# A change to a kernel

A Trainium2 kernel in Tile. Each change is traced through the code before it is run; then its result is given, and at the end why.

## The inputs

From the reference program:

~~~python
D_MODEL = 1024
BATCH = 1
SEQ = 512
DEPTH = 1
DEC_BATCH = 1
DEC_SEQ = 1024
PAST_LEN = 128
N_FOURIER_GROUPS = 4
FOURIER_GROUP_DIM = 128
FOURIER_WIDTH = N_FOURIER_GROUPS * FOURIER_GROUP_DIM
N_RET_HEADS = 8
RET_QK_DIM = 64
RET_V_DIM = 128
RET_QK_WIDTH = N_RET_HEADS * RET_QK_DIM
RET_V_WIDTH = N_RET_HEADS * RET_V_DIM
CHUNK = 128
ROPE_THETA = 10000.0
D_FF = 2816
CONV_WIDTH = 3
NORM_EPS = 1e-6
GN_EPS = 1e-5
IN_SPLITS = [FOURIER_WIDTH, RET_QK_WIDTH, RET_QK_WIDTH, RET_V_WIDTH, RET_V_WIDTH, D_MODEL, D_MODEL]
IN_WIDTH = sum(IN_SPLITS)
kernel_name = "hybrid_fnet_retention_convglu_encoder"
_drawn_inputs = setup_inputs
def setup_inputs(seed: int = 0) -> dict:
    key = jax.random.key(seed)
    ks = jax.random.split(key, 16)
    f32 = jnp.float32
    gamma0 = 1.0 - 2.0 ** (-5.0 - np.arange(N_RET_HEADS, dtype=np.float32))
    logit0 = jnp.asarray(np.log(gamma0 / (1.0 - gamma0)).astype(np.float32))
    decay_logit = logit0[None, None, :] + 0.05 * jax.random.normal(ks[7], (DEPTH, 2, N_RET_HEADS), f32)
    return {
        "x_prompt": jax.random.normal(ks[0], (BATCH, SEQ, D_MODEL), f32),
        "x_sample": jax.random.normal(ks[1], (DEC_BATCH, DEC_SEQ, D_MODEL), f32),
        "norm1_g": 1.0 + 0.02 * jax.random.normal(ks[2], (DEPTH, D_MODEL), f32),
        "w_in": jax.random.normal(ks[3], (DEPTH, D_MODEL, IN_WIDTH), f32) * D_MODEL ** -0.5,
        "w_four_proj": jax.random.normal(ks[4], (DEPTH, FOURIER_WIDTH, D_MODEL), f32) * FOURIER_WIDTH ** -0.5,
        "w_ret_proj": jax.random.normal(ks[5], (DEPTH, RET_V_WIDTH, D_MODEL), f32) * RET_V_WIDTH ** -0.5,
        "w_out": jax.random.normal(ks[6], (DEPTH, D_MODEL, D_MODEL), f32) * D_MODEL ** -0.5,
        "ret_decay_logit": decay_logit,
        "norm2_g": 1.0 + 0.02 * jax.random.normal(ks[8], (DEPTH, D_MODEL), f32),
        "w_up": jax.random.normal(ks[9], (DEPTH, D_MODEL, 2 * D_FF), f32) * D_MODEL ** -0.5,
        "conv_w": jax.random.normal(ks[10], (DEPTH, CONV_WIDTH, D_FF), f32) * CONV_WIDTH ** -0.5,
        "conv_b": 0.01 * jax.random.normal(ks[11], (DEPTH, D_FF), f32),
        "w_down": jax.random.normal(ks[12], (DEPTH, D_FF, D_MODEL), f32) * D_FF ** -0.5,
        "final_norm_g": 1.0 + 0.02 * jax.random.normal(ks[13], (D_MODEL,), f32),
    }
def setup_inputs(seed=0):
    import zlib
    import numpy as np
    out = dict(_drawn_inputs(seed))
    spreads = {}
    factors = {'norm1_g': 3.409, 'norm2_g': 4.077, 'conv_b': 23.395, 'final_norm_g': 7.509}
    for name, (base, spread) in spreads.items():
        noise = np.random.default_rng([zlib.crc32(name.encode()), seed]).standard_normal(out[name].shape)
        drawn = base * np.exp(spread * noise) if base else spread * noise
        out[name] = __import__('jax').numpy.asarray(drawn.astype(out[name].dtype))
    for name, factor in factors.items():
        out[name] = (out[name] * factor).astype(out[name].dtype)
    return out
~~~

## The kernel

This version passes the check below. Parts that the changes do not touch are left out, as marked.

~~~python
from contextlib import ExitStack
import numpy as np
import concourse.bass as bass
from concourse import mybir
F32 = mybir.dt.float32
F32R = mybir.dt.float32r
AF = mybir.ActivationFunctionType
ALU = mybir.AluOpType
PSUM = bass.MemoryType.PSUM
DRAM = bass.MemoryType.DRAM
P = 128
KD = 8
TC = 512
FF = 22
HEADS = 8
EPS = 1e-6
GN_EPS = 1e-5
LOG2E = 1.4426950408889634
SEQS = ((0, 4, 0, 1), (4, 8, 1, 2))
SL_F, SL_GA, SL_GRET, SL_QKV, SL_GB = 0, 4, 12, 20, 36
SL_RP, SL_WO, SL_DL = 44, 52, 60
N_SLABS = 62
DN_GROUPS = ((0, 2), (2, 5), (5, 8), (8, 11))
OPS = ("A11", "S1", "S2", "A12", "S3", "S4", "A22")
C_ID, C_CS, C_POS, C_SEL, C_END = 0, 128, 256, 260, 388
R_A1, R_A2, R_COS, R_SIN, R_END = 0, 128, 256, 512, 1024
V_G1, V_G2, V_GF, V_CW, V_CB, V_DL, V_END = 0, 8, 16, 24, 90, 112, 128
def emit(ctx, tc, x, wsl, wup, wdq, wd0, wfour, tab, cst, rcst, vec, out):
    nc = tc.nc
    const = ctx.enter_context(tc.tile_pool(name="const", bufs=1))
    dram = ctx.enter_context(tc.tile_pool(name="spill", bufs=1, space=DRAM))
    uctx, wctx = ExitStack(), ExitStack()
    upool = uctx.enter_context(tc.tile_pool(name="u", bufs=24))
    psp = ctx.enter_context(tc.tile_pool(name="ps", bufs=8, space=PSUM))
    def bank(cols=512):
        t = psp.tile([P, 512], F32, name="bank", tag="bank")
        return t if cols == 512 else t[:, :cols]
    cs = const.tile([P, C_END], F32, name="cs")
    vc = const.tile([P, V_END], F32, name="vc")
    ones = const.tile([P, 1], F32, name="ones")
    nc.gpsimd.memset(ones, 1.0)
    warm = const.tile([P, 1], F32, name="warm")
    nc.scalar.activation(warm, ones, AF.Identity)
    mhalf = const.tile([P, 8], F32, name="mhalf")
    nc.gpsimd.memset(mhalf, -0.5)
    two = const.tile([P, 1], F32, name="two")
    nc.gpsimd.memset(two, 2.0)
    ident = cs[:, C_ID:C_ID + P]
    nc.sync.dma_start(vc, vec)
    def spill(name):
        return dram.tile([P, TC], F32, name=name, tag=name)
# ... lines 52 to 55 left out
    def utile(kind, dtype=F32R):
        return upool.tile([P, TC], dtype, name=kind, tag=kind)
    def split(h, l, src):
        nc.scalar.copy(h, src)
        nc.vector.tensor_tensor(l, src, h.bitcast(F32), op=ALU.subtract)
    state = {"ww": (1152, 1032)}
    def tmp(name):
        pool, tag, bufs = state["tmp"]
        return pool.tile([P, TC], F32, name=name, tag=tag, bufs=bufs)
    def wtiles():
        wpool = state["w"]
        wide, cols = state["ww"]
        r = wpool.tile([P, wide], F32, name="wr", tag="wr", bufs=2)
        state["turn"] += 1
        pool, n = (state["wx"], 1) if state["wx"] and state["turn"] % 5 == 4 or state["turn"] < 0 else (wpool, 4)
        return (r, *(pool.tile([P, cols], F32R, name=x, tag=x, bufs=n) for x in ("wl", "wh")))
    def slab(src, cols=1024):
        r, l, h = wtiles()
        nc.sync.dma_start(r[:, :cols], src)
        split(h[:, :cols], l[:, :cols], r[:, :cols])
        return h, l
    def slab_piece(src, k, r, hl):
        if r is None:
            r, *lh = wtiles()
            hl = lh[::-1]
        c = slice(k * 256, (k + 1) * 256)
        nc.sync.dma_start(r[:, c], src[:, c])
        split(hl[0][:, c], hl[1][:, c], r[:, c])
        return r, hl
    def wslab(i):
        return slab(wsl[i])
    def mm3(o, lh, ll, rh, rl, first, last, go_on=False):
        nc.tensor.matmul(o, lh, rh, start=first, stop=False, skip_group_check=go_on)
        nc.tensor.matmul(o, ll, rh, start=False, stop=False, skip_group_check=go_on)
        nc.tensor.matmul(o, lh, rl, start=False, stop=last, skip_group_check=go_on)
    def proj_steps(ps, w, act):
        for k in range(KD):
            c = slice(k * P, (k + 1) * P)
            mm3(ps, w[0][:, c], w[1][:, c], act[0][k], act[1][k], k == 0, k == KD - 1)
            if k in (2, 5):
                yield
    def proj(w, act):
        ps = bank()
        for _ in proj_steps(ps, w, act):
            pass
        return ps
    def rstd_cols(acc, n=4):
        ps = bank(n)
        for c in range(n):
            nc.tensor.matmul(ps[:, c:c + 1], acc[:, c * P:(c + 1) * P], ones, start=True, stop=True)
        v = const.tile([P, 4], F32, name="nv", tag="nv", bufs=1)[:, :n]
        r = const.tile([P, 4], F32, name="nr", tag="nr", bufs=9)[:, :n]
        nc.vector.tensor_scalar(v, ps, 1.0 / 1024.0, EPS, op0=ALU.mult, op1=ALU.add)
        nc.gpsimd.tensor_tensor(r, v, mhalf[:, 0:n], op=ALU.pow)
        return r
    def rstd_rows(r, n=4):
        ps = bank()
        for c in range(n):
            nc.tensor.matmul(ps[:, c * P:(c + 1) * P], r[:, c:c + 1].broadcast_to([P, P]), ident,
                             start=True, stop=True)
        return ps
    class SumSq:
        def __init__(self, first=None, pool=False):
            self.acc, self.first, self.pool = None, first, pool
        def add(self, src, pool=False):
            sq = (self.first if self.acc is None and self.first is not None else tmp("sq"))[:, :src.shape[1]]
            if self.pool or pool:
                nc.gpsimd.tensor_tensor(sq, src, src, op=ALU.mult)
            else:
                nc.scalar.activation(sq, src, AF.Square)
            if self.acc is None:
                self.acc = sq
            else:
                (nc.gpsimd if self.pool else nc.vector).tensor_tensor(self.acc, self.acc, sq, op=ALU.add)
    state["w"] = wctx.enter_context(tc.tile_pool(name="w", bufs=4, reuse_waits="tile"))
    bctx = ExitStack()
    rc = bctx.enter_context(tc.tile_pool(name="rc", bufs=1, reuse_waits="tile"))
    state.update(wx=bctx.enter_context(tc.tile_pool(name="wx", bufs=1, reuse_waits="tile")), turn=-1)
    fctx = ExitStack()
    pqp = fctx.enter_context(tc.tile_pool(name="pq", bufs=1, side="right", reuse_waits="tile"))
    f1ctx = ExitStack()
    fp = f1ctx.enter_context(tc.tile_pool(name="f1", bufs=13, side="right", reuse_waits="tile"))
    state["tmp"] = fp, "f2", 13
    u = [None] * 3
    rcol, rrow = [None] * 3, [None] * 3
    class Prep:
        def __init__(self, t):
            self.t = t
            self.ss = SumSq(rc.tile([P, R_END], F32, name="rs", tag="rs")[:, :TC] if t == 0 else None, t == 2)
            self.xs = []
            u[t] = ([], [])
        def fetch(self):
            k = len(self.xs)
            if self.t == 1:
                xs = tmp("xs")
            else:
                xs = pqp.tile([P, 516], F32, name="xs", tag=f"pq1{k // 4}{k // 2 % 2}{'hl'[k % 2]}")[:, :TC]
            nc.sync.dma_start(xs, x[self.t, len(self.xs)])
            self.xs.append(xs)
        def scale(self):
            k = len(u[self.t][0])
            xs = self.xs[k]
            g = vc[:, V_G1 + k:V_G1 + k + 1]
            h, l = utile("uh"), utile("ul")
            nc.scalar.activation(h, xs, AF.Identity, scale=g)
            nc.vector.scalar_tensor_tensor(l, xs, g, h.bitcast(F32), op0=ALU.mult, op1=ALU.subtract)
            u[self.t][0].append(h)
            u[self.t][1].append(l)
        def square(self, k):
            self.ss.add(self.xs[k], self.t == 1 and k % 2 == 1)
            self.xs[k] = None
        def cols(self):
            rcol[self.t] = rstd_cols(self.ss.acc)
        def rows(self):
            ps = rstd_rows(rcol[self.t])
            rrow[self.t] = rc.tile([P, TC], F32, name=f"rrow{self.t}")
            nc.scalar.copy(rrow[self.t], ps)
    def f_slab(pr, kk):
        return wslab(SL_F + 2 * pr + kk)
    def f_mm(ps, g, t, k):
        c = slice((k % 4) * 256 + g % 2 * P, (k % 4) * 256 + (g % 2 + 1) * P)
        w = wf[g // 2][k // 4]
        mm3(ps, w[0][:, c], w[1][:, c], u[t][0][k], u[t][1][k], k == 0, k == KD - 1)
    ft = {}
    def f_evac(t, g, ps):
        ft[t, g] = fp.tile([P, TC], F32, name="ft", tag="f2")
        nc.scalar.copy(ft[t, g], ps)
    def f_proj(t, g):
        ps = bank()
        for k in range(KD):
            f_mm(ps, g, t, k)
        f_evac(t, g, ps)
    pq = {}
    z64 = [[fp.tile([P, n, 4], F32R, name=f"z64{i}{n}", bufs=1) for i in range(2)] for _, n, _, _ in SEQS]
    def channel_dft(si, pr):
        c0, ncs, t0, nt = SEQS[si]
        zt = []
        for c2 in range(ncs // 2):
            ps = bank()
            zh = fp.tile([P, 512], F32R, name="zh", tag="f2")
            zl = fp.tile([P, 512], F32R, name="zl", tag="f2")
            for j in range(2):
                c = 2 * c2 + j
                b = slice(j * 256, (j + 1) * 256)
                o = ps[:, b].rearrange("p (q g j) -> p q g j", q=2, g=2)
                for gi in range(2):
                    src = ft[t0 + c // 4, 2 * pr + gi]
                    nc.tensor.matmul(o[:, :, gi], src[:, (c % 4) * P:(c % 4 + 1) * P],
                                     cs[:, C_CS:C_CS + P], start=True, stop=True)
            for j in range(2):
                c = 2 * c2 + j
                b = slice(j * 256, (j + 1) * 256)
                r = rcol[t0 + c // 4][:, c % 4:c % 4 + 1]
                nc.scalar.activation(zh[:, b], ps[:, b], AF.Identity, scale=r)
                nc.vector.scalar_tensor_tensor(zl[:, b], ps[:, b], r, zh.bitcast(F32)[:, b],
                                               op0=ALU.mult, op1=ALU.subtract)
            for z, zz in ((zh, z64[si][0]), (zl, z64[si][1])):
                nc.vector.tensor_copy(zz[:, 2 * c2:2 * c2 + 2, 2 * pr:2 * pr + 2],
                                      z.bitcast(F32).rearrange("p (c q x) -> p c q x", c=2, q=2)[:, :, 1, 0:128:64])
            zt.append((zh, zl))
        return zt
    def sequence_dft(si, zts):
        c0, ncs, t0, nt = SEQS[si]
        spans = nt
        acc = {pr: [[bank(258) for _ in range(spans)] for _ in range(2)] for pr in zts}
        acc64 = [bank(258) for _ in range(spans)] if 1 in zts else []
        per = 4 // (2 * spans)
        for c in range(ncs):
            if c % per == 0:
                th, tl = slab(tab[si * 2 + c // per], 1032)
            b = (c % 2) * 256
            for pr, zt in zts.items():
                zh, zl = zt[c // 2]
                for q in range(2):
                    for s in range(spans):
                        col = ((c % per) * 2 * spans + q * spans + s) * 258
                        m = slice(b + q * P, b + (q + 1) * P)
                        args = (th[:, col:col + 258], tl[:, col:col + 258], c == 0, c == ncs - 1)
                        mm3(acc[pr][q][s], zh[:, m], zl[:, m], *args)
                        if q == 0 and pr == 1:
                            mm3(acc64[s][0:4], z64[si][0][:, c], z64[si][1][:, c], *args)
            yield
        w = spans * 258
        for pr in zts:
            for q in range(2):
                h, l = (pqp.tile([P, w], F32R, name=f"pq{x}", tag=f"pq{si}{pr}{q}{x}") for x in "hl")
                for s in range(spans):
                    m = slice(s * 258, (s + 1) * 258)
                    split(h[:, m], l[:, m], acc[pr][q][s])
                pq[si, pr, q] = h, l
        if not acc64:
            return
        m64 = fp.tile([P, 516], F32, name="m64", tag="m64", bufs=1)
        n64 = pqp.tile([P, w], F32R, name=f"n64{si}")
        for s in range(spans):
            nc.scalar.copy(m64[0:4, s * 258:(s + 1) * 258], acc64[s][0:4])
        for s in range(spans):
            m = slice(s * 258, (s + 1) * 258)
            ps = bank(258)
            nc.tensor.matmul(ps, cs[0:4, C_SEL:C_SEL + P], m64[0:4, m], start=True, stop=True)
            nc.scalar.copy(n64[:, m], ps)
            nc.vector.tensor_tensor(n64[32:64, m], ps[32:64], n64.bitcast(F32)[32:64, m], op=ALU.subtract)
        pq[si, 64] = n64
    def gate(pool, tag, ps, t, bufs=None):
        sg = pool.tile([P, TC], F32, name="sg", tag=tag, bufs=bufs)
        nc.vector.tensor_tensor(sg, ps, rrow[t], op=ALU.mult)
        nc.scalar.activation(sg, sg, AF.Sigmoid)
        return sg
    def gb_main(ns, pool, tag, bufs=None):
        for n in ns:
            wgb = wslab(SL_GB + n)
            for t in range(3):
                ps = bank()
                for _ in proj_steps(ps, wgb, u[t]):
                    yield
                sg = gate(pool, tag, ps, t, bufs)
                nc.scalar.dma_start(sb_d[n][t], sg)
                yield
    preps = [Prep(t) for t in range(3)]
    wf = [[None] * 2 for _ in range(2)]
    raw = [None] * 2
    for k in range(4):
        preps[0].fetch()
        for pr in range(2):
            raw[pr], wf[pr][0] = slab_piece(wsl[SL_F + 2 * pr], k, raw[pr], wf[pr][0])
        preps[0].scale()
    for kk in range(4):
        preps[0].fetch()
    for pr in range(2):
        wf[pr][1] = f_slab(pr, 1)
    state["turn"] = -N_SLABS
    for k in range(4):
        preps[0].scale()
    for k in range(KD):
        preps[1].fetch()
    nc.sync.dma_start(cs, cst)
    for k in range(KD):
        preps[0].square(k)
    fps = [bank() for _ in range(4)]
    for k in range(KD):
        for g in range(4):
            f_mm(fps[g], g, 0, k)
    preps[0].cols()
    for g in range(4):
        f_evac(0, g, fps[g])
    for k in range(KD):
        preps[1].scale()
        preps[1].square(k)
    def small(name, cols=16):
        return rc.tile([P, cols], F32, name=name)
    dl = vc[:, V_DL:V_DL + 16]
    a = const.tile([P, 16], F32, name="nv", tag="nv", bufs=1)
    e, z, z2, pl = (fp.tile([P, 16], F32, name=n, bufs=1) for n in ("de", "dz", "dz2", "dp"))
    nc.vector.scalar_tensor_tensor(a, dl, -1.0, dl, op0=ALU.mult, op1=ALU.max)
    nc.vector.tensor_scalar(a, a, -LOG2E, None, op0=ALU.mult)
    nc.gpsimd.tensor_tensor(e, two.broadcast_to([P, 16]), a, op=ALU.pow)
    for k in range(KD):
        preps[2].fetch()
    f_proj(1, 0)
    z00 = channel_dft(0, 0)
    f_proj(1, 1)
    z01 = channel_dft(0, 1)
    preps[1].cols()
    for k in range(KD):
        preps[2].scale()
    for i, _ in enumerate(sequence_dft(0, {0: z00, 1: z01})):
        preps[2].square(2 * i)
        preps[2].square(2 * i + 1)
    f_proj(2, 0)
    nc.vector.tensor_scalar(z, e, 2.0, None, op0=ALU.add)
    nc.vector.reciprocal(z2, z)
    nc.vector.tensor_tensor(z, e, z2, op=ALU.mult)
    nc.vector.tensor_tensor(z2, z, z, op=ALU.mult)
    nc.vector.tensor_scalar(pl, z2, 2.0 / 19.0, None, op0=ALU.mult)
    for m in (17, 15, 13, 11, 9, 7, 5, 3):
        nc.vector.scalar_tensor_tensor(pl, pl, 2.0 / m, z2, op0=ALU.add, op1=ALU.mult)
    nc.vector.scalar_tensor_tensor(pl, pl, 2.0, z, op0=ALU.add, op1=ALU.mult)
    nc.vector.tensor_scalar(z, dl, 0.0, None, op0=ALU.min)
    nc.vector.tensor_tensor(z, z, pl, op=ALU.subtract)
    f_proj(2, 1)
    preps[2].cols()
    l2 = const.tile([P, 16], F32, name="nv", tag="nv", bufs=1)
    nc.vector.tensor_scalar(l2, z, LOG2E, None, op0=ALU.mult)
    ex = rc.tile([P, 2, 2, 8], F32, name="ex")
    for which in range(2):
        for d in range(2):
            col = C_POS + 2 * which + d
            nc.vector.tensor_scalar(ex[:, which, d], l2[:, 8 * d:8 * d + 8], cs[:, col:col + 1],
                                    0.0 if which else -3.0, op0=ALU.mult, op1=ALU.add)
    qk_dec = rc.tile([P, 2, 2, 8], F32, name="qk_dec")
    gx = small("gx", 8)
    nc.vector.tensor_scalar(gx[0:64], l2[0:64, 0:8], 128.0, None, op0=ALU.mult)
    nc.vector.tensor_scalar(gx[64:128], l2[64:128, 8:16], 128.0, None, op0=ALU.mult)
    g128 = small("g128", 8)
    nc.gpsimd.tensor_tensor(g128, two.broadcast_to([P, 8]), gx, op=ALU.pow)
    nc.gpsimd.tensor_tensor(qk_dec.rearrange("p a b c -> p (a b c)"), two.broadcast_to([P, 32]),
                            ex.rearrange("p a b c -> p (a b c)"), op=ALU.pow)
    rs = rc.tile([P, R_END], F32, name="rs", tag="rs")
    nc.sync.dma_start(rs, rcst)
    decD, decT = {}, {}
    def decay_d(hp):
        D = rc.tile([P, 2, P], F32, name="D", tag="D", bufs=4)
        for i in range(2):
            h = 2 * hp + i
            nc.vector.tensor_scalar(D[:, i], rs[:, R_A1:R_A1 + P], l2[:, h:h + 1], None, op0=ALU.mult)
            nc.vector.scalar_tensor_tensor(D[:, i], rs[:, R_A2:R_A2 + P], l2[:, 8 + h:9 + h], D[:, i],
                                           op0=ALU.mult, op1=ALU.add)
        D = D.rearrange("p h n -> p (h n)")
        decD[hp] = D
        for q in range(4):
            m = slice(64 * q, 64 * (q + 1))
            nc.gpsimd.tensor_tensor(D[:, m], two.broadcast_to([P, 64]), D[:, m], op=ALU.pow)
    def decay_t(hp):
        TD = rc.tile([P, 2, P], F32, name="TD", tag="TD", bufs=2)
        ps = bank(256)
        for i in range(2):
            h = 2 * hp + i
            nc.vector.tensor_copy(TD[:, i].rearrange("p (d j) -> p d j", d=2),
                                  qk_dec[:, 0, :, h].unsqueeze(2).broadcast_to([P, 2, 64]))
            nc.tensor.transpose(ps[:, i * P:(i + 1) * P], TD[:, i], ident)
        decT[hp] = TD.rearrange("p h n -> p (h n)")
        nc.vector.tensor_copy(decT[hp], ps)
    z10 = channel_dft(1, 0)
    for hp in range(4):
        decay_d(hp)
    todo = [(t, g) for g in (2, 3) for t in (1, 2)]
    for i, _ in enumerate(sequence_dft(1, {0: z10})):
        if i % 2 == 0 and todo:
            f_proj(*todo.pop(0))
    state["turn"] = -1
    for q in preps:
        q.rows()
    z11 = channel_dft(1, 1)
    fill = gb_main(range(1), fp, "f2", 13)
    next(fill)
    for _ in sequence_dft(1, {1: z11}):
        next(fill, None)
    list(fill)
    f1ctx.close()
    f2ctx = ExitStack()
    f2 = f2ctx.enter_context(tc.tile_pool(name="f2", bufs=2, side="right", reuse_waits="tile"))
    for n in range(KD):
        ra, wl, wh = wtiles()
        rb = ra[:, 640:1152]
        nc.sync.dma_start(ra, wfour[n])
        nc.vector.tensor_tensor(ra[:, 0:256], ra[:, 0:256], rb[:, 0:256], op=ALU.add)
        nc.vector.tensor_tensor(ra[:, 256:512], ra[:, 256:512], rb[:, 256:512], op=ALU.subtract)
        split(wh[:, :640], wl[:, :640], ra[:, :640])
        nc.vector.tensor_copy(wh[64:96, 512:640], wl[64:96, 512:640])
        br = f2.tile([P, 3 * TC], F32, name="br", tag="br")
        for si, (c0, ncs, t0, nt) in enumerate(SEQS):
            S = nt * TC
            b = br[:, t0 * TC:t0 * TC + S]
            for s in range(nt):
                m = slice(s * 258, (s + 1) * 258)
                pe, po = bank(258), bank(258)
                for q, ps in ((1, po), (0, pe)):
                    for pr in range(2):
                        c = slice((2 * q + pr) * P, (2 * q + pr + 1) * P)
                        h, l = pq[si, pr, q]
                        mm3(ps, wh[:, c], wl[:, c], h[:, m], l[:, m], pr == 0, q == 1 and pr == 1)
                    if q == 0:
                        nc.tensor.matmul(ps, wh[:, 512:640], pq[si, 64][:, m], start=False, stop=True)
                ob = f2.tile([P, 258], F32, name="ob", tag="ob")
                nc.scalar.copy(ob, po)
                lo = s * 258
                hi = min(lo + 258, S // 2 + 1)
                nc.vector.tensor_tensor(b[:, lo:hi], pe[:, :hi - lo], ob[:, :hi - lo], op=ALU.add)
                rl, rh = max(lo, 1), min(hi, S // 2)
                nc.vector.tensor_tensor(b[:, S - rl:S - rh:-1], pe[:, rl - lo:rh - lo], ob[:, rl - lo:rh - lo],
                                        op=ALU.subtract)
        wga = wslab(SL_GA + n)
        for t in range(3):
            sg = gate(f2, "sga", proj(wga, u[t]), t)
            nc.vector.tensor_tensor(sg, sg, br[:, t * TC:(t + 1) * TC], op=ALU.mult)
            nc.sync.dma_start(ma_d[n][t], sg)
# ... lines 432 to 434 left out
    def drive(main):
        for _ in main:
            for sd in list(sides):
                if next(sd, sides) is sides:
                    sides.remove(sd)
    rctx = ExitStack()
    rp = rctx.enter_context(tc.tile_pool(name="ret", bufs=2, side="right", reuse_waits="tile"))
    qbds = []
    for i in range(2):
        qbd = rp.tile([P, 2, P], F32, name=f"qbd{i}", tag=f"qbd{i}", bufs=1)
        nc.gpsimd.memset(qbd, 0.0)
        qbds.append(qbd)
    turn = [0]
    class Seq:
        def __init__(self, hp, si):
            self.hp, self.si = hp, si
            self.S, self.qd, self.os = {}, {}, {}
            self.st = None
        def s_tile(self, c):
            if c not in self.S:
                self.S[c] = rp.tile([P, 256], F32, name="S", tag="S", bufs=8)
            return self.S[c]
    def ret_chunk(sq, c, ps):
        hp = sq.hp
        c0, ncs, t0, nt = SEQS[sq.si]
        S = sq.S
        pr = rp.tile([P, 512], F32, name="pr", tag="pr")
        nc.scalar.activation(pr, ps, AF.Identity, scale=rcol[t0 + c // 4][:, c % 4:c % 4 + 1])
        v = pr[:, 256:512]
        t1 = rp.tile([P, 4, 2, 32], F32, name="t1", tag="t1")
        t2 = rp.tile([P, 4, 2, 32], F32, name="t2", tag="t2", bufs=1)
        cos = rs[:, R_COS + 32 * c:R_COS + 32 * (c + 1)]
        sin = rs[:, R_SIN + 64 * c:R_SIN + 64 * (c + 1)].rearrange("p (s j) -> p s j", s=2)
        nc.vector.tensor_tensor(t1.rearrange("p a s j -> p (a s) j"),
                                pr[:, 0:256].rearrange("p (a j) -> p a j", j=32),
                                cos.unsqueeze(1).broadcast_to([P, 8, 32]), op=ALU.mult)
        nc.vector.tensor_tensor(t2, pr[:, 0:256].rearrange("p (a s j) -> p a s j", s=2, j=32)[:, :, ::-1, :],
                                sin.unsqueeze(1).broadcast_to([P, 4, 2, 32]), op=ALU.mult)
        r = rp.tile([P, 384], F32, name="r", tag="r")
        t1f, t2f = (q.rearrange("p a s j -> p a (s j)") for q in (t1, t2))
        nc.vector.tensor_tensor(r[:, 0:256].rearrange("p (h d j) -> p h d j", h=2, d=2),
                                t1f[:, 0:2].unsqueeze(2).broadcast_to([P, 2, 2, 64]),
                                t2f[:, 0:2].unsqueeze(2).broadcast_to([P, 2, 2, 64]), op=ALU.add)
        rk = r[:, 256:384].rearrange("p (h j) -> p h j", h=2)
        nc.vector.tensor_tensor(rk, t1f[:, 2:4], t2f[:, 2:4], op=ALU.add)
        kd = rp.tile([P, 2, 2, 64], F32, name="kd", tag="kd")
        nc.gpsimd.tensor_tensor(kd, rk.unsqueeze(2).broadcast_to([P, 2, 2, 64]),
                                qk_dec[:, 1, :, 2 * hp:2 * hp + 2].rearrange("p d h -> p h d")
                                .unsqueeze(3).broadcast_to([P, 2, 2, 64]), op=ALU.mult)
        yield
        yield
        tp = bank(384)
        for i in (2, 0, 1):
            nc.tensor.transpose(tp[:, i * P:(i + 1) * P], r[:, i * P:(i + 1) * P], ident)
        kT = rp.tile([P, P], F32, name="kT", tag="kT")
        nc.scalar.copy(kT, tp[:, 256:384])
        qbd = qbds[turn[0] % 2]
        turn[0] += 1
        nc.scalar.copy(qbd[0:64, 0], tp[0:64, 0:P])
        nc.vector.tensor_copy(qbd[64:128, 1], tp[64:128, P:2 * P])
        qd = sq.qd[c] = rp.tile([P, 256], F32, name="qd", tag="qd", bufs=9)
        nc.vector.tensor_tensor(qd, tp[:, 0:256], decT[hp], op=ALU.mult)
        yield
        sp = bank(256)
        nc.tensor.matmul(sp, kT, qbd.rearrange("p h n -> p (h n)"), start=True, stop=True)
        sT = rp.tile([P, 256], F32, name="sT", tag="sT")
        nc.vector.scalar_tensor_tensor(sT, sp, 0.125, decD[hp], op0=ALU.mult, op1=ALU.mult)
        yield
        kvp = bank()
        for i in range(2):
            m = slice(i * P, (i + 1) * P)
            nc.tensor.matmul(kvp[:, 256 + i * P:256 + (i + 1) * P], kd[:, i].rearrange("p d j -> p (d j)"),
                             v[:, m], start=True, stop=True)
        for i in range(2):
            m = slice(i * P, (i + 1) * P)
            nc.tensor.matmul(kvp[:, m], sT[:, m], v[:, m], start=True, stop=True)
        if c == 0:
            nc.gpsimd.memset(sq.s_tile(0)[0:64], 0.0)
        if c + 1 < ncs:
            nxt = sq.s_tile(c + 1)
            if c == 0:
                nc.scalar.copy(nxt[0:64], kvp[0:64, 256:512])
            else:
                for i in range(2):
                    m = slice(i * P, (i + 1) * P)
                    nc.vector.scalar_tensor_tensor(nxt[0:64, m], S[c][0:64, m],
                                                   g128[0:64, 2 * hp + i:2 * hp + i + 1],
                                                   kvp[0:64, 256 + i * P:256 + (i + 1) * P],
                                                   op0=ALU.mult, op1=ALU.add)
        else:
            nc.gpsimd.memset(S[c][64:128], 0.0)
        if c > 0:
            nc.scalar.copy(S[c - 1][64:128], kvp[64:128, 256:512])
        sq.os[c] = rp.tile([P, 256], F32, name="o", tag="o", bufs=12)
        nc.scalar.copy(sq.os[c], kvp[:, 0:256])
        if c == ncs - 1:
            sides.append(ret_states(sq))
    def ret_states(sq):
        hp = sq.hp
        c0, ncs, t0, nt = SEQS[sq.si]
        S, qd, os = sq.S, sq.qd, sq.os
        for c in range(ncs - 2, 0, -1):
            for i in range(2):
                m = slice(i * P, (i + 1) * P)
                nc.vector.scalar_tensor_tensor(S[c - 1][64:128, m], S[c][64:128, m],
                                               g128[64:128, 2 * hp + i:2 * hp + i + 1],
                                               S[c - 1][64:128, m], op0=ALU.mult, op1=ALU.add)
        yield
        for q in range(nt):
            st = rp.tile([P, 4, 2, 6], F32, name="st", tag="st")
            mv = rp.tile([P, 4, 2, 2], F32, name="mv", tag="mv")
            rr = rp.tile([P, 8], F32, name="rr", tag="rr")
# ... lines 547 to 567 left out
            yield
    def ret_store(sq, q, i, sg):
        t = SEQS[sq.si][2] + q
        ps = bank()
        for j in range(4):
            nc.tensor.transpose(ps[:, j * P:(j + 1) * P], sq.os[4 * q + j][:, i * P:(i + 1) * P], ident)
        nc.vector.tensor_tensor(sg, ps, sg, op=ALU.mult)
        nc.sync.dma_start(og_d[2 * sq.hp + i][t], sg)
    def ret_stores(todo):
        for args in todo:
            ret_store(*args)
            yield
    def ret_main():
        for hp in range(4):
# ... lines 582 to 601 left out
            for t in range(3):
                for i in range(2):
# ... lines 604 to 606 left out
                    g = rp.tile([P, TC], F32, name="g", tag="g")
                    sg = rp.tile([P, TC], F32, name="sg", tag="sg", bufs=4)
# ... lines 609 to 626 left out
    cp = cctx.enter_context(tc.tile_pool(name="mrg", bufs=5, side="right", reuse_waits="tile"))
    def og_split(t):
        gh, gl = [], []
        for k in range(KD):
            o = cp.tile([P, TC], F32, name="og", tag="st")
            l = cp.tile([P, TC], F32R, name="gl", tag="gl", bufs=KD)
            h = cp.tile([P, TC], F32R, name="gh", tag="gh", bufs=KD)
            nc.sync.dma_start(o, og_d[k][t])
            split(h, l, o)
            gh.append(h)
            gl.append(l)
        return gh, gl
# ... lines 639 to 645 left out
    def left(name, bufs=1, stack=ctx):
        return stack.enter_context(tc.tile_pool(name=name, bufs=bufs, reuse_waits="tile"))
    def right(name, bufs, stack):
        return stack.enter_context(tc.tile_pool(name=name, bufs=bufs, side="right", reuse_waits="tile"))
    state["wx"] = None
    rrp = left("rr")
    rr = [rrp.tile([P, TC], F32, name=f"rr{t}") for t in range(3)]
# ... lines 653 to 661 left out
    def optile(home):
        return home.tile([P, TC], F32R, name="op", tag="op")
    def op_split(i, src):
        l, h = optile(homes[i]), optile(homes[i])
        split(h, l, src)
        return h, l
    def norm2(t, ss):
        r = rstd_cols(ss.acc)
        yield
        ps = rstd_rows(r)
        nc.scalar.copy(rr[t], ps)
    uop = {name: [None] * 4 for name in OPS}
    def u_ops(k):
        a = {}
        for row, t in ((1, 1), (2, 2)):
            for c in range(2):
                kk = k + 4 * c
                v = xp.tile([P, TC], F32, name="xs", tag="xs")
# ... lines 680 to 697 left out
    def chain(*gens):
        for g in gens:
            yield from g
            yield
    def w_ops(src, w):
        raw = wp.tile([P, 2048], F32, name="wr", tag="wr", bufs=2)[:, :4 * w]
        nc.sync.dma_start(raw, src)
        b = raw.rearrange("p (b c) -> p b c", b=4)
        def hl(src, n):
            tag, bufs = ("w", 4) if n == 2 else ("w4", 1)
            l = wp.tile([P, n * 512], F32R, name=tag + "l", tag=tag + "l", bufs=bufs)[:, :n * w]
            h = wp.tile([P, n * 512], F32R, name=tag + "h", tag=tag + "h", bufs=bufs)[:, :n * w]
            split(h, l, src)
            return [(h[:, i * w:(i + 1) * w], l[:, i * w:(i + 1) * w]) for i in range(n)]
        b11, b21 = hl(raw[:, :2 * w], 2)
        ta = wp.tile([P, 1024], F32, name="wt", tag="wt", bufs=2)[:, :2 * w]
        nc.vector.tensor_tensor(ta.rearrange("p (b c) -> p b c", b=2), b[:, 2:4], b[:, 0:3:2], op=ALU.subtract)
        t1, t3 = hl(ta, 2)
        tb = wp.tile([P, 1024], F32, name="wt", tag="wt", bufs=2)[:, :2 * w]
# ... lines 717 to 720 left out
        return {"A11": b11, "A12": b21, "S4": b22, "A22": t4, "S1": t1, "S2": t2, "S3": t3}
    def product(ps, w, act, name, start=False):
        n = len(act[name])
        for k, (h, l) in enumerate(act[name]):
            c = slice(k * P, (k + 1) * P)
            wh, wl = w[name]
            mm3(ps, wh[:, c], wl[:, c], h, l, start and k == 0, k == n - 1, not start)
# ... lines 728 to 748 left out
    def tick():
        for it in list(late):
            if next(it, late) is late:
                late.remove(it)
    def quads(jobs):
        prev = None
        for prep, act, cols, sink, after in jobs:
# ... lines 756 to 770 left out
    for it, t in enumerate(order):
        mh, ml = [], []
        for n in range(KD):
            w = wslab(SL_RP + n)
            ps = proj(w, og)
            l = mp.tile([P, TC], F32R, name="ml", tag="ml")
            h = mp.tile([P, TC], F32R, name="mh", tag="mh")
            sb = cp.tile([P, TC], F32, name="sb", tag="st")
            ma = cp.tile([P, TC], F32, name="ma", tag="st")
# ... lines 780 to 796 left out
        ss = SumSq(rr[0] if t == 0 else None)
        for n in range(KD):
            w = wslab(SL_WO + n)
            ps = proj(w, (mh, ml))
            xr = xp.tile([P, TC], F32, name="xs", tag="xs")
# ... lines 802 to 809 left out
    for _ in pend or ():
# ... lines 811 to 813 left out
    for _ in u_ops(3):
        pass
    nctx.close()
    def dspill(name, cols):
        return dram.tile([P, cols], F32, name=name, tag=name)
    opd = []
    for p in range(FF // 2):
        first, second, s12, s34 = dspill(f"da{p}", TC), *(dspill(f"d{x}{p}", 2 * TC) for x in "bcd")
        opd.append({"A11": first, "A12": second[:, :TC], "A22": second[:, TC:], "S1": s12[:, :TC],
                    "S2": s12[:, TC:], "S3": s34[:, :TC], "S4": s34[:, TC:], "tiles": (first, second, s12, s34)})
    def conv_gelu(dp, j, g, n):
        cw = [vc[:, V_CW + 3 * j + i:V_CW + 3 * j + i + 1] for i in range(3)]
        hc = dp.tile([P, n], F32, name="hc", tag="hc")
        nc.scalar.activation(hc, g, AF.Identity, bias=vc[:, V_CB + j:V_CB + j + 1], scale=cw[1])
        nc.vector.scalar_tensor_tensor(hc[:, 1:], g[:, :n - 1], cw[0], hc[:, 1:], op0=ALU.mult, op1=ALU.add)
        nc.vector.scalar_tensor_tensor(hc[:, :n - 1], g[:, 1:], cw[2], hc[:, :n - 1], op0=ALU.mult, op1=ALU.add)
        nc.scalar.activation(hc, hc, AF.Gelu)
        return hc
    def up_job(dp, j, act, half, after):
        g = dp.tile([P, 2 * half], F32, name="g", tag="g", bufs=2)
        v = dp.tile([P, 2 * half], F32, name="v", tag="v")
        lo, hi = slice(0, half), slice(half, 2 * half)
# ... lines 836 to 849 left out
        def done():
            hc = conv_gelu(dp, j, g, 2 * half)
            nc.vector.tensor_tensor(hc, v, hc, op=ALU.mult)
            after(j, hc)
# ... lines 854 to 857 left out
    H = TC // 2
    LO, HI = slice(0, H), slice(H, TC)
    OPS0 = ("one", "s12h", "s12l", "x1h", "x1l", "s34h", "s34l")
    op0_d = [{name: dram.tile([P, TC], F32, name=f"o{name}{k}", tag=f"o{name}{k}") for name in OPS0}
             for k in range(4)]
    def op0_split(k, name, src):
        h, l = (xp0.tile([P, TC], F32R, name="hl", tag="hl", bufs=2) for _ in range(2))
        split(h, l, src)
        nc.sync.dma_start(op0_d[k][name + "h"], h.bitcast(F32))
        nc.sync.dma_start(op0_d[k][name + "l"], l.bitcast(F32))
    def ops0(k):
        xk = []
        for kk in (k, k + 4):
            v = xp0.tile([P, TC], F32, name="xk", tag="xk")
# ... lines 872 to 876 left out
        one = xp0.tile([P, TC], F32R, name="hl", tag="hl", bufs=2)
# ... lines 878 to 882 left out
        s = xp0.tile([P, TC], F32, name="xk", tag="xk")
# ... lines 884 to 894 left out
    def y_load(t, n):
        if (t, n) in early:
            tag = early[t, n]
            ys[t, n] = xp0.tile([P, TC], F32, name="y", tag=tag, bufs=3 if tag == "xk" else 2)
        elif (t, n) not in ys:
            ys[t, n] = yp.tile([P, TC], F32, name="y", tag="y", bufs=9)
        nc.sync.dma_start(ys[t, n], x2_d[n][t])
    held = []
    def spill_pair(j, a):
# ... lines 904 to 908 left out
        d = opd[j // 2]["tiles"]
        lo, hi = slice(0, TC), slice(TC, 2 * TC)
        nc.sync.dma_start(d[0], a0[:, lo])
        nc.sync.dma_start(d[1], a1)
        s12 = tp.tile([P, 2 * TC], F32, name="v", tag="v")
# ... lines 914 to 916 left out
        s34 = tp.tile([P, 2 * TC], F32, name="v", tag="v")
# ... lines 918 to 920 left out
    for j, _ in enumerate(quads([up_job(tp, j, uop, TC, spill_pair) for j in range(FF)])):
# ... lines 922 to 928 left out
    def final(home, t, m, ss, fast):
        pool, tag, bufs = home
        cols = m.stop - m.start
        for _ in range(2):
            yield
        r = rstd_cols(ss.acc, cols // P)
        for _ in range(2):
            yield
        ps = rstd_rows(r, cols // P)
        rw = pool.tile([P, TC], F32, name="fr", tag=tag, bufs=bufs)[:, :cols]
        nc.scalar.copy(rw, ps[:, :cols])
        for n in range(KD):
# ... lines 941 to 946 left out
            if not fast:
                yield
    def y_done(t, n, m, ss):
        y = ys[t, n][:, m]
        ss.add(y)
        nc.scalar.activation(y, y, AF.Identity, scale=vc[:, V_GF + n:V_GF + n + 1])
        if t:
            nc.sync.dma_start(x2_d[n][t], y)
    def final_rows(t, ss):
        for _ in range(2):
            yield
        r = rstd_cols(ss.acc)
        for _ in range(2):
            yield
        nc.scalar.copy(rr[t], rstd_rows(r))
    def final_late(t, n):
        y = opa.tile([P, TC], F32, name="fy", tag="op")
        nc.sync.dma_start(y, x2_d[n][t])
        nc.vector.tensor_tensor(y, y, rr[t], op=ALU.mult)
        nc.sync.dma_start(out[t, n], y)
    def down_job(gi, q, act, sums):
        p0, p1 = DN_GROUPS[gi]
        def sink(what, ps):
# ... lines 970 to 986 left out
    def act_ops(p):
        ops = {}
        for name in OPS:
            l, h = (optile(home) for home in pair_homes[p])
            nc.sync.dma_start(l.bitcast(F32), opd[p][name])
            nc.scalar.copy(h, l.bitcast(F32))
            nc.vector.tensor_tensor(l, l.bitcast(F32), h.bitcast(F32), op=ALU.subtract)
            ops[name] = h, l
        return ops
    uop0 = {name: [None] * 4 for name in OPS}
    def u_ops0():
        def get(k, name):
            o = optile(opa)
            nc.sync.dma_start(o.bitcast(F32), op0_d[k][name])
            return o
# ... lines 1002 to 1009 left out
    def down_jobs():
        sums = None
        for gi, (p0, p1) in enumerate(DN_GROUPS):
            pairs = [act_ops(p) for p in range(p0, p1)]
            act = {name: [o[name] for o in pairs] for name in OPS}
            if gi == len(DN_GROUPS) - 1:
                sums = {t: SumSq(yp.tile([P, TC], F32, name=f"acc{t}")) for t in (1, 2)}
# ... lines 1017 to 1024 left out
    for _ in quads(down_jobs()):
# ... lines 1026 to 1034 left out
    def keep(j, a):
        pool, tag, bufs = ap[0 if j < 11 else 1 if j < 20 else 2]
        l, h = (pool.tile([P, TC], F32R, name=x, tag=tag, bufs=bufs) for x in ("al", "ah"))
        split(h, l, a)
        acts[j] = h, l
    for j, _ in enumerate(quads([up_job(t0p, j, uop0, H, keep) for j in range(FF)])):
# ... lines 1041 to 1045 left out
    for n in range(KD):
        ys[0, n] = opa.tile([P, TC], F32, name="y", tag="op")
        nc.sync.dma_start(ys[0, n], x2_d[n][0])
    for n in range(KD):
        ps = bank()
# ... lines 1051 to 1060 left out
        ss = SumSq()
# ... lines 1062 to 1077 left out
    xs = np.concatenate([np.asarray(inputs["x_prompt"])[0], np.asarray(inputs["x_sample"])[0]], axis=0)
    x = f(xs.reshape(3, TC, KD, P).transpose(0, 2, 3, 1))
    def cols(w, n):
        return w[:, n * P:(n + 1) * P].reshape(KD, P, P).transpose(1, 0, 2).reshape(P, 1024)
# ... lines 1082 to 1088 left out
    for pr in range(2):
# ... lines 1090 to 1105 left out
    for gi, (p0, p1) in enumerate(DN_GROUPS):
        rows = w_dn[2 * P * p0:2 * P * p1].reshape(p1 - p0, 2, P, 2, 4, P)
# ... lines 1108 to 1113 left out
    rows = np.zeros((P, 1152 // P, 1024), np.float32)
    for pr in range(2):
        for gi in range(2):
# ... lines 1117 to 1127 left out
    tab = []
    for S, spans in ((512, 1), (1024, 2)):
# ... lines 1130 to 1133 left out
        per = 2 // spans
        both = both.reshape(S // (P * per), per, P, spans * 516).transpose(0, 2, 1, 3)
        tab.append(both.reshape(-1, P, 1032))
    tab = f(np.concatenate(tab))
# ... lines 1138 to 1165 left out
def kernel(**inputs):
# ... lines 1167 to 1171 left out
    args = [nc.dram_tensor(n, a.shape, F32, kind="ExternalInput").ap() for n, a in arrays]
    out = nc.dram_tensor("out", (3, KD, P, TC), F32, kind="ExternalOutput").ap()
# ... lines 1174 to 1179 left out
~~~

## The check

Each version is built for the chip and then run in the instruction-level simulator with its race detector on. The run must end, and the outputs must be finite and agree with the reference within bounds. A version can fail by a data race, a semaphore race, a deadlock, NaN or inf, wrong values, a read of memory that it has not written, or a refusal by the build. The simulator fills memory that was never written with NaN and refuses most reads of bytes that still belong to an earlier tile. Tile gives a tile its slot at its first write; tiles of one tag take their slots in the order in which the code first writes them, while other ready work may be reordered; a deadlock over slots is found when the kernel is built.

## Change 1, to the kernel above

~~~diff
--- before.py
+++ after.py
@@ -117,8 +117,11 @@
     class SumSq:
         def __init__(self, first=None, pool=False):
             self.acc, self.first, self.pool = None, first, pool
-        def add(self, src, pool=False):
-            sq = (self.first if self.acc is None and self.first is not None else tmp("sq"))[:, :src.shape[1]]
+        def add(self, src, pool=False, inplace=False):
+            if inplace:
+                sq = src
+            else:
+                sq = (self.first if self.acc is None and self.first is not None else tmp("sq"))[:, :src.shape[1]]
             if self.pool or pool:
                 nc.gpsimd.tensor_tensor(sq, src, src, op=ALU.mult)
             else:
@@ -162,7 +165,7 @@
             u[self.t][0].append(h)
             u[self.t][1].append(l)
         def square(self, k):
-            self.ss.add(self.xs[k], self.t == 1 and k % 2 == 1)
+            self.ss.add(self.xs[k], self.t == 1 and k % 2 == 1, self.t > 0)
             self.xs[k] = None
         def cols(self):
             rcol[self.t] = rstd_cols(self.ss.acc)
@@ -177,42 +180,62 @@
         w = wf[g // 2][k // 4]
         mm3(ps, w[0][:, c], w[1][:, c], u[t][0][k], u[t][1][k], k == 0, k == KD - 1)
     ft = {}
+    fx = [[fp.tile([P, 1], F32, name=f"fx{si}{g}", bufs=1) for g in range(4)] for si in range(2)]
     def f_evac(t, g, ps):
-        ft[t, g] = fp.tile([P, TC], F32, name="ft", tag="f2")
-        nc.scalar.copy(ft[t, g], ps)
+        f = ft[t, g] = fp.tile([P, TC], F32, name="ft", tag="f2")
+        r = rrow[t]
+        lo = (TC // 2, TC, 0)[t]
+        if lo:
+            nc.vector.tensor_tensor(f[:, :lo], ps[:, :lo], r[:, :lo], op=ALU.mult)
+        if lo < TC:
+            nc.vector.tensor_tensor(f[:, lo + 1:], ps[:, TC - 1:lo:-1], r[:, TC - 1:lo:-1], op=ALU.mult)
+            nc.vector.scalar_tensor_tensor(fx[min(t, 1)][g], ps[:, lo:lo + 1], (TC * (1 + min(t, 1)) * 128.0) ** -0.5,
+                                           r[:, lo:lo + 1], op0=ALU.mult, op1=ALU.mult)
+            nc.gpsimd.memset(f[:, lo:lo + 1], 0.0)
     def f_proj(t, g):
         ps = bank()
         for k in range(KD):
             f_mm(ps, g, t, k)
         f_evac(t, g, ps)
+    cr = fp.tile([P, P], F32, name="cr", bufs=1)
+    pm = fp.tile([P, 2], F32, name="pm", bufs=1)
+    nc.gpsimd.memset(pm[:, 0:1], 1.0)
+    nc.gpsimd.memset(pm[:, 1:2], -1.0)
     pq = {}
-    z64 = [[fp.tile([P, n, 4], F32R, name=f"z64{i}{n}", bufs=1) for i in range(2)] for _, n, _, _ in SEQS]
+    z64 = [[fp.tile([P, n // 2 + 1, 4], F32R, name=f"z64{i}{n}", bufs=1) for i in range(2)] for _, n, _, _ in SEQS]
     def channel_dft(si, pr):
         c0, ncs, t0, nt = SEQS[si]
+        half = ncs // 2
         zt = []
-        for c2 in range(ncs // 2):
+        for c2 in range(half // 2):
             ps = bank()
             zh = fp.tile([P, 512], F32R, name="zh", tag="f2")
             zl = fp.tile([P, 512], F32R, name="zl", tag="f2")
             for j in range(2):
                 c = 2 * c2 + j
-                b = slice(j * 256, (j + 1) * 256)
-                o = ps[:, b].rearrange("p (q g j) -> p q g j", q=2, g=2)
+                o = ps[:, j * 256:(j + 1) * 256].rearrange("p (q g j) -> p q g j", q=2, g=2)
                 for gi in range(2):
-                    src = ft[t0 + c // 4, 2 * pr + gi]
-                    nc.tensor.matmul(o[:, :, gi], src[:, (c % 4) * P:(c % 4 + 1) * P],
-                                     cs[:, C_CS:C_CS + P], start=True, stop=True)
-            for j in range(2):
-                c = 2 * c2 + j
-                b = slice(j * 256, (j + 1) * 256)
-                r = rcol[t0 + c // 4][:, c % 4:c % 4 + 1]
-                nc.scalar.activation(zh[:, b], ps[:, b], AF.Identity, scale=r)
-                nc.vector.scalar_tensor_tensor(zl[:, b], ps[:, b], r, zh.bitcast(F32)[:, b],
-                                               op0=ALU.mult, op1=ALU.subtract)
+                    g = 2 * pr + gi
+                    up = ft[t0 + nt - 1, g][:, (nt == 1) * 256:]
+                    m = slice(c * P, (c + 1) * P)
+                    nc.tensor.matmul(o[:, :, gi], ft[t0, g][:, m], cs[:, C_CS:C_CS + P], start=True, stop=False)
+                    nc.tensor.matmul(o[:, :, gi], up[:, m], cr, start=False, stop=True)
+            split(zh, zl, ps)
             for z, zz in ((zh, z64[si][0]), (zl, z64[si][1])):
                 nc.vector.tensor_copy(zz[:, 2 * c2:2 * c2 + 2, 2 * pr:2 * pr + 2],
                                       z.bitcast(F32).rearrange("p (c q x) -> p c q x", c=2, q=2)[:, :, 1, 0:128:64])
             zt.append((zh, zl))
+        ps = bank(256)
+        zx = fp.tile([P, TC], F32R, name="zx", tag="f2")
+        zh, zl = zx[0:1, 0:256], zx[0:1, 256:512]
+        o = ps[0:1].rearrange("p (q g j) -> p q g j", q=2, g=2)
+        for gi in range(2):
+            nc.tensor.matmul(o[:, :, gi], fx[si][2 * pr + gi], cs[:, C_CS:C_CS + P], start=True, stop=True)
+        split(zh, zl, ps[0:1])
+        for z, zz in ((zh, z64[si][0]), (zl, z64[si][1])):
+            nc.vector.tensor_copy(zz[0:1, half, 2 * pr:2 * pr + 2],
+                                  z.bitcast(F32).rearrange("p (q x) -> p q x", q=2)[:, 1, 0:128:64])
+        zt.append((zh, zl))
         return zt
     def sequence_dft(si, zts):
         c0, ncs, t0, nt = SEQS[si]
@@ -220,7 +243,10 @@
         acc = {pr: [[bank(258) for _ in range(spans)] for _ in range(2)] for pr in zts}
         acc64 = [bank(258) for _ in range(spans)] if 1 in zts else []
         per = 4 // (2 * spans)
-        for c in range(ncs):
+        half = ncs // 2
+        mid = fp.tile([P, TC], F32R, name="mid", tag="f2")[0:1, :258]
+        nc.scalar.copy(mid.rearrange("p (a b) -> p a b", b=2), pm[0:1].unsqueeze(1).broadcast_to([1, 129, 2]))
+        for c in range(half):
             if c % per == 0:
                 th, tl = slab(tab[si * 2 + c // per], 1032)
             b = (c % 2) * 256
@@ -230,10 +256,17 @@
                     for s in range(spans):
                         col = ((c % per) * 2 * spans + q * spans + s) * 258
                         m = slice(b + q * P, b + (q + 1) * P)
-                        args = (th[:, col:col + 258], tl[:, col:col + 258], c == 0, c == ncs - 1)
+                        args = (th[:, col:col + 258], tl[:, col:col + 258], c == 0, c == half - 1)
                         mm3(acc[pr][q][s], zh[:, m], zl[:, m], *args)
                         if q == 0 and pr == 1:
                             mm3(acc64[s][0:4], z64[si][0][:, c], z64[si][1][:, c], *args)
+            for pr, zt in zts.items() if c == 0 else ():
+                zh, zl = zt[-1]
+                for s in range(spans):
+                    for i, z in enumerate((zh, zl)):
+                        nc.tensor.matmul(acc[pr][0][s], z[:, 0:P], mid, start=False, stop=False)
+                        if pr == 1:
+                            nc.tensor.matmul(acc64[s][0:4], z64[si][i][0:1, half], mid, start=False, stop=False)
             yield
         w = spans * 258
         for pr in zts:
@@ -289,6 +322,8 @@
     for k in range(KD):
         preps[1].fetch()
     nc.sync.dma_start(cs, cst)
+    nc.gpsimd.tensor_copy(cr[:, :65], cs[:, C_CS:C_CS + 65])
+    nc.gpsimd.tensor_scalar(cr[:, 65:], cs[:, C_CS + 65:C_CS + P], -1.0, None, op0=ALU.mult)
     for k in range(KD):
         preps[0].square(k)
     fps = [bank() for _ in range(4)]
@@ -296,11 +331,14 @@
         for g in range(4):
             f_mm(fps[g], g, 0, k)
     preps[0].cols()
+    preps[0].rows()
     for g in range(4):
         f_evac(0, g, fps[g])
     for k in range(KD):
         preps[1].scale()
         preps[1].square(k)
+    preps[1].cols()
+    preps[1].rows()
     def small(name, cols=16):
         return rc.tile([P, cols], F32, name=name)
     dl = vc[:, V_DL:V_DL + 16]
@@ -315,12 +353,13 @@
     z00 = channel_dft(0, 0)
     f_proj(1, 1)
     z01 = channel_dft(0, 1)
-    preps[1].cols()
     for k in range(KD):
         preps[2].scale()
-    for i, _ in enumerate(sequence_dft(0, {0: z00, 1: z01})):
-        preps[2].square(2 * i)
-        preps[2].square(2 * i + 1)
+        preps[2].square(k)
+    preps[2].cols()
+    preps[2].rows()
+    for _ in sequence_dft(0, {0: z00, 1: z01}):
+        pass
     f_proj(2, 0)
     nc.vector.tensor_scalar(z, e, 2.0, None, op0=ALU.add)
     nc.vector.reciprocal(z2, z)
@@ -333,7 +372,6 @@
     nc.vector.tensor_scalar(z, dl, 0.0, None, op0=ALU.min)
     nc.vector.tensor_tensor(z, z, pl, op=ALU.subtract)
     f_proj(2, 1)
-    preps[2].cols()
     l2 = const.tile([P, 16], F32, name="nv", tag="nv", bufs=1)
     nc.vector.tensor_scalar(l2, z, LOG2E, None, op0=ALU.mult)
     ex = rc.tile([P, 2, 2, 8], F32, name="ex")
@@ -380,11 +418,8 @@
         decay_d(hp)
     todo = [(t, g) for g in (2, 3) for t in (1, 2)]
     for i, _ in enumerate(sequence_dft(1, {0: z10})):
-        if i % 2 == 0 and todo:
-            f_proj(*todo.pop(0))
+        f_proj(*todo.pop(0))
     state["turn"] = -1
-    for q in preps:
-        q.rows()
     z11 = channel_dft(1, 1)
     fill = gb_main(range(1), fp, "f2", 13)
     next(fill)
~~~

### Trace

1. Hunks in order.
- `SumSq.add` gains `inplace`, making `sq = src`. `Prep.square` sets it for t of 1 and 2.
- New `fp` tiles: eight `fx` [P,1], `cr` [P,P], `pm` [P,2]. `z64` shrinks to n//2+1 groups.
- `f_evac` scales by `rrow[t]`, reverses the upper half of the sequence, zeroes one column and puts the middle token in `fx`.
- `channel_dft` uses half the chunks with two accumulating matmuls, and adds a one-row `zx` pair.
- `sequence_dft` runs `half` chunks, plus K=1 matmuls against `mid`.
- `cols`/`rows` move earlier, and the `f_proj` pops happen on every trip.

2. Are squares in place destructive? `scale()` reads `xs[k]` on the scalar and vector engines before `square(k)`, for t=1 and t=2 alike, and no printed line reads it afterwards. `self.acc = sq` keeps `xs[0]`. For t=2 that is the slot tagged `pq100h`, next written by the evacuation in `sequence_dft(1, {0: z10})`, after `preps[2].cols()`. `y_done` calls `add(y)` with the default False and is unaffected. Tile tracks the write-after-read. Closed.

3. Is `rrow` written before `f_evac` reads it? `preps[0].rows()` precedes the first `f_evac`; `preps[1].rows()` precedes `f_proj(1, 0)`; `preps[2].rows()` precedes `f_proj(2, 0)`. `rstd_rows` needs `ident`, part of `cs`, whose DMA is earlier. At the first `rows()`, four `fps` banks are live plus one or two more, out of 8.

4. Slices in `f_evac`.
- t=0: lo=256. `f[:, :256]` is forward. `f[:, 257:]` has 255 columns and `ps[:, 511:256:-1]` has 255, so f[256+m] = x[512-m]. Column 256 is set to zero.
- t=1: lo=512, only the forward write, 512 columns.
- t=2: lo=0. `f[:, 1:]` has 511 columns and `ps[:, 511:0:-1]` has 511, so f[m] = x[1024-m]. Column 0 is set to zero, and `fx[1]` takes token 512.
All 512 columns are written in every case. Each vector instruction has one PSUM and one SBUF tensor, which the Trainium skill allows (at most one tensor input from PSUM). The memset goes to SBUF, legal for GpSimd.

5. Is the fold right? Cosine over the sequence is even, sine odd. `cr` copies columns 0..64 and negates 65..127. Column 64 is the one copied to `z64` (q=1, x=0 or 64) and used with the q=0 table, hence a cosine column; the rest of q=1 is odd, as `pe - ob` for the mirrored rows confirms. Column 64 also meets the q=1 table; that product belongs to no term of a real result, so its weight has to be zero already. `cr` is written in full, after the `cs` DMA.

6. PSUM groups in `channel_dft`. For each (j, gi): `start=True, stop=False`, then `start=False, stop=True` on the same strided columns. By the skill's PSUM page, `first_mm` clears the bits of the whole bank on the written quadrants, so an interleaved start would spoil a partial sum. Here each pair finishes before the next start, and clearing bits leaves data intact. All 512 columns are filled (2 j × 2 gi × 128). `split` then reads a full bank.

7. Chunk indices. si=0: half=2, one c2; `up = ft[0,g][:, 256:]`, m = 0:128 and 128:256. si=1: half=4, c2 = 0, 1; `up = ft[2,g]`, m up to 384:512. `zt[c // 2]` reaches 0 and 1 respectively; `zt[-1]` is the `zx` pair. Tables: si=0 has per=2 and uses tab[0]; si=1 has per=1 and uses tab[2]..tab[5], rows 0..511. In range.

8. The middle row. `ps[0:1]` gets two M=1 matmuls into separate columns, and only partition 0 is read. `zz[0:1, half, 2*pr:2*pr+2]` is written for both pr before `z64[si][i][0:1, half]` is read, since that read needs pr==1. `mid` is 258 columns of +1, -1; for s=1 the start 258 is even, so the sign stays (-1)^k. The sine vanishes there, so only q=0 is right. In `sequence_dft` the c=0 `mm3` calls for all pr set the bits in every bank first; the K=1 matmuls accumulate with start and stop False, and c=half-1 (1 or 3) stops. The operands are F32R written as F32R, with matching shapes [1,128]×[1,258] and [1,4]×[1,258].

9. Is the scale of `fx` right? It uses (S·128)^-0.5 with S 512 or 1024. The lines that build the table are left out; the printed lines do not contradict the factor, and it is not guessed at. A mismatch would give wrong values.

10. `f2` slots, 13. At the first `f_evac`: 8 `xs` + 4 `ft` = 12, the sq tiles drained. Before the first sequence: ft of t=1 (2) + z00 (3) + z01 (3) + mid = 9. In `sequence_dft(1, {0})`: z10 has 5, mid 1, four new ft = 10. z11 adds 5, giving 15, but z10 and its mid are freed by matmuls earlier in PE order, which wait on nothing later. `todo` has 4 entries and the generator yields 4 times: pops match.

11. Banks: `sequence_dft(0)` 4+1; `sequence_dft(1,{0})` 4 + one `f_proj`; `sequence_dft(1,{1})` 4+2 plus one of `fill` = 7. Fits 8.

12. Slab turns: tab slabs after `turn = -1` drop from 8 to 4, so the turn%5 phase shifts by one. Four `w` slots and one `wx` slot still leave room for any five consecutive slabs to be live at once. The tag `nv` is now taken in the order preps 0, preps 1, `a`, preps 2, `l2`; `a` is read at once by `e`, and `l2` still comes last of these.

13. Space, bytes per partition. const 2560, u 98304, w 42240, rc 16704, wx 8256, pq 28224, fp 29344: 225632 before. Growth: fx 256, cr 512, pm 32, z64 -64: +736, giving 226368. That exceeds 208 KiB, and so did the old version. The later `ret` phase has 168064 on the left plus at least 59968 in `rp` = 228032, unchanged and accepted. The new peak lies below that, so there is room.

14. Neighbours and removed lines. The old `rcol` scaling in `channel_dft` is replaced by `rrow`; `rcol` is still written for `ret_chunk`. The `rs` tile serves t=0's sum and is reallocated only after its `cols()`. New GpSimd instructions touch SBUF only: `cr` from `cs`, and memsets ordered by tile tracking.

15. Weighing. No fault closes on the printed lines. Riskiest is the middle-token path: K=1 accumulation into `acc` and `acc64`, closed by `if c == 0` placing it after the starting `mm3` and before the stop. What remains open is the hidden table scale and builder acceptance of the one-row operands. The forecast is that the version passes.

Verdict before the run: it passes the check (chance of passing: 80 in 100).

### Result

The version passed the check.

## Why change 1 passed

A near version deadlocked:

~~~text
DeadlockException: Deadlock detected!
Tile wh_732 (needed by I-734, InstTensorCopy from kernel.py::59) is waiting for a slot of tag 'wh' (without tag= or offset=, a tile's tag is its name) of pool 'wx' (bufs=1); all of that tag's slots are held by wh_726.
Tile wr_972 (needed by I-975, InstDMACopy from kernel.py::74) is waiting for a slot of tag 'wr' (without tag= or offset=, a tile's tag is its name) of pool 'w' (bufs=2); all of that tag's slots are held by wr_730, wr_966.
[cut]
~~~

From that version to this one (the hunks that bear on the fault; one other is left out):

~~~diff
--- before.py
+++ after.py
@@ -190,5 +190,6 @@
         if lo < TC:
             nc.vector.tensor_tensor(f[:, lo + 1:], ps[:, TC - 1:lo:-1], r[:, TC - 1:lo:-1], op=ALU.mult)
-            nc.vector.tensor_tensor(fx[min(t, 1)][g], ps[:, lo:lo + 1], r[:, lo:lo + 1], op=ALU.mult)
+            nc.vector.scalar_tensor_tensor(fx[min(t, 1)][g], ps[:, lo:lo + 1], (TC * (1 + min(t, 1)) * 128.0) ** -0.5,
+                                           r[:, lo:lo + 1], op0=ALU.mult, op1=ALU.mult)
             nc.gpsimd.memset(f[:, lo:lo + 1], 0.0)
     def f_proj(t, g):
@@ -198,4 +199,7 @@
         f_evac(t, g, ps)
     cr = fp.tile([P, P], F32, name="cr", bufs=1)
+    pm = fp.tile([P, 2], F32, name="pm", bufs=1)
+    nc.gpsimd.memset(pm[:, 0:1], 1.0)
+    nc.gpsimd.memset(pm[:, 1:2], -1.0)
     pq = {}
     z64 = [[fp.tile([P, n // 2 + 1, 4], F32R, name=f"z64{i}{n}", bufs=1) for i in range(2)] for _, n, _, _ in SEQS]
@@ -241,5 +245,6 @@
         per = 4 // (2 * spans)
         half = ncs // 2
-        mid = slab(tab[si * 2 + half // per, 0:1, 0:spans * 258], spans * 258, 1)
+        mid = fp.tile([P, TC], F32R, name="mid", tag="f2")[0:1, :258]
+        nc.scalar.copy(mid.rearrange("p (a b) -> p a b", b=2), pm[0:1].unsqueeze(1).broadcast_to([1, 129, 2]))
         for c in range(half):
             if c % per == 0:
@@ -259,8 +264,8 @@
                 zh, zl = zt[-1]
                 for s in range(spans):
-                    args = *(m[0:1, s * 258:(s + 1) * 258] for m in mid), False, False
-                    mm3(acc[pr][0][s], zh[:, 0:P], zl[:, 0:P], *args)
-                    if pr == 1:
-                        mm3(acc64[s][0:4], z64[si][0][0:1, half], z64[si][1][0:1, half], *args)
+                    for i, z in enumerate((zh, zl)):
+                        nc.tensor.matmul(acc[pr][0][s], z[:, 0:P], mid, start=False, stop=False)
+                        if pr == 1:
+                            nc.tensor.matmul(acc64[s][0:4], z64[si][i][0:1, half], mid, start=False, stop=False)
             yield
         w = spans * 258
~~~

The easiest place to break was where `sequence_dft` gets `mid`. After `state["turn"] = -N_SLABS`, `turn` is negative until `state["turn"] = -1`, so the test in `wtiles` sends every `wl` and `wh` to pool `wx` with one slot per tag.

The near version took `mid` through `slab(...)` before the loop, then asked for chunk 0's slab. Its `mid` matmuls stood after chunk 0's `mm3` calls in the same c == 0 trip. `mid` could not give back its slot until TensorE had passed matmuls needing chunk 0's `wh`, which was waiting for that slot. The message shows this: `wh_732` waits in `wx` (bufs=1) on `wh_726`, likely chunk 0's table and `mid`. The wait of `wr_972` on `wr_730` likely follows, because the split of `wr_730` cannot finish.

The passing version writes `mid` into tag `f2` of `fp` as ±1 from `pm`, with the table scale moved into `fx`. It takes no slab slot, and each table's slot frees after its own matmuls. Only 9 of the 13 `f2` slots are live by the trace's count at the first sequence. The deciding rule comes from the code and the message: a tile that cannot be released until a later tile of its tag has been used needs a second slot.

On a chip. No chip run of this version is shown, and a pass in the simulator leaves that open.

The trace in hindsight. The forecast was right. Step 10 came nearest to deciding it, since it counts `mid` among the 13 `f2` slots. Step 12 examines slab slots only after `turn = -1`; nothing in the trace follows the negative turns, where five table slabs (one, then four) share one `wx` slot. That is the risk the near run exposed, and it was left unclosed.

Step 5's zero weight for column 64 and step 9's scale rested on left-out lines; the run settles that the values agree, along with builder acceptance of the one-row operands. The byte sums of step 13 recount to 225632, 736, 226368 and 59968.

To carry over. When a change keeps one more tile from a rotating helper alive across the helper's next call, evaluate the helper's pool choice at that point and check the slot count there, including modes such as a negative `turn` that leave one slot.
